# A change to a kernel

A Trainium2 kernel in raw Bass. Each change is traced through the code before it is run; then its result is given, and at the end why.

## The inputs

From the reference program:

~~~python
D_MODEL = 1024
BATCH = 1
SEQ = 1024
DEPTH = 2
DEC_BATCH = 8
DEC_SEQ = 4
PAST_LEN = 4096
PAGE_SIZE = 128
N_A_LAYERS = DEPTH // 2
N_B_LAYERS = DEPTH - N_A_LAYERS
MLSTM_HEADS = 8
MLSTM_DV = D_MODEL // MLSTM_HEADS
MLSTM_DQK = MLSTM_DV // 2
MLSTM_CHUNK = 64
MLSTM_IN = 2 * MLSTM_HEADS * MLSTM_DQK + 2 * MLSTM_HEADS * MLSTM_DV + 2 * MLSTM_HEADS
ATTN_HEAD_DIM = 64
ATTN_Q_HEADS = D_MODEL // ATTN_HEAD_DIM
ATTN_KV_HEADS = 4
ATTN_GROUP = ATTN_Q_HEADS // ATTN_KV_HEADS
WINDOW = 128
N_BUCKETS = 32
MAX_EXACT = N_BUCKETS // 2
MAX_DISTANCE = 128
D_FF = 4 * D_MODEL
EPS = 1e-6
kernel_name = "yoco_mlstm_swa_sink_hybrid_step"
F32 = jnp.float32
_drawn_inputs = setup_inputs
def setup_inputs(seed: int = 0) -> dict:
    key = jax.random.key(seed)
    ks = jax.random.split(key, 24)
    nrm = jax.random.normal
    H, DK, DV = MLSTM_HEADS, MLSTM_DQK, MLSTM_DV
    HQD = ATTN_Q_HEADS * ATTN_HEAD_DIM
    return {
        "x_prompt": nrm(ks[0], (BATCH, SEQ, D_MODEL), F32),
        "x_sample": nrm(ks[1], (DEC_BATCH, DEC_SEQ, D_MODEL), F32),
        "state_C": 0.3 * nrm(ks[2], (N_A_LAYERS, DEC_BATCH, H, DK, DV), F32),
        "state_n": 0.3 * nrm(ks[3], (N_A_LAYERS, DEC_BATCH, H, DK), F32),
        "state_m": 0.5 * nrm(ks[4], (N_A_LAYERS, DEC_BATCH, H), F32),
        "cache_k": nrm(ks[5], (DEC_BATCH, WINDOW, ATTN_KV_HEADS, ATTN_HEAD_DIM), F32),
        "cache_v": nrm(ks[6], (DEC_BATCH, WINDOW, ATTN_KV_HEADS, ATTN_HEAD_DIM), F32),
        "norm_mix": 1.0 + 0.02 * nrm(ks[7], (DEPTH, D_MODEL), F32),
        "norm_ffn": 1.0 + 0.02 * nrm(ks[8], (DEPTH, D_MODEL), F32),
        "w_mlstm_in": nrm(ks[9], (N_A_LAYERS, D_MODEL, MLSTM_IN), F32) * D_MODEL ** -0.5,
        "b_igate": 0.1 * nrm(ks[10], (N_A_LAYERS, H), F32),
        "b_fgate": jnp.linspace(3.0, 6.0, H, dtype=F32)[None, :] + 0.1 * nrm(ks[11], (N_A_LAYERS, H), F32),
        "mlstm_norm": 1.0 + 0.02 * nrm(ks[12], (N_A_LAYERS, H * DV), F32),
        "w_mlstm_out": nrm(ks[13], (N_A_LAYERS, H * DV, D_MODEL), F32) * (H * DV) ** -0.5,
        "kv_norm": 1.0 + 0.02 * nrm(ks[14], (D_MODEL,), F32),
        "w_kv": nrm(ks[15], (D_MODEL, 2 * ATTN_KV_HEADS * ATTN_HEAD_DIM), F32) * D_MODEL ** -0.5,
        "w_q": nrm(ks[16], (N_B_LAYERS, D_MODEL, HQD), F32) * D_MODEL ** -0.5,
        "attn_sinks": 0.5 * nrm(ks[17], (N_B_LAYERS, ATTN_Q_HEADS), F32),
        "w_attn_out": nrm(ks[18], (N_B_LAYERS, HQD, D_MODEL), F32) * HQD ** -0.5,
        "rel_bias": 0.5 * nrm(ks[19], (N_BUCKETS, ATTN_Q_HEADS), F32),
        "w_up": nrm(ks[20], (DEPTH, D_MODEL, D_FF), F32) * D_MODEL ** -0.5,
        "w_down": nrm(ks[21], (DEPTH, D_FF, D_MODEL), F32) * D_FF ** -0.5,
        "final_norm": 1.0 + 0.02 * nrm(ks[22], (D_MODEL,), F32),
    }
def setup_inputs(seed=0):
    import zlib
    import numpy as np
    out = dict(_drawn_inputs(seed))
    spreads = {}
    factors = {'mlstm_norm': 5.324,
     'kv_norm': 22.695,
     'attn_sinks': 35.569,
     'final_norm': 22.609,
     'norm_ffn': 4.111}
    for name, (base, spread) in spreads.items():
        noise = np.random.default_rng([zlib.crc32(name.encode()), seed]).standard_normal(out[name].shape)
        drawn = base * np.exp(spread * noise) if base else spread * noise
        out[name] = __import__('jax').numpy.asarray(drawn.astype(out[name].dtype))
    for name, factor in factors.items():
        out[name] = (out[name] * factor).astype(out[name].dtype)
    return out
~~~

## The kernel

This version passes the check below. Parts that the changes do not touch are left out, as marked.

~~~python
from contextlib import ExitStack
import concourse.bass as bass
from concourse import mybir
F32 = mybir.dt.float32
F32R = mybir.dt.float32r
ALU = mybir.AluOpType
ACT = mybir.ActivationFunctionType
AX_X = mybir.AxisListType.X
P = 128
D = 1024
SEQ = 1024
DEC_B, DEC_S = 8, 4
SAMP = DEC_B * DEC_S
TOK = SEQ + SAMP
# ... lines 15 to 17 left out
HEADS, DK, DV = 8, 64, 128
NPAIR = HEADS // 2
LC = 128
NCH = SEQ // LC
NT = NCH + 1
# ... lines 23 to 40 left out
class At:
    def __init__(self, const, index=None, per=0):
        self.const, self.index, self.per = const, index, per
    def __add__(self, n):
        return At(self.const + n, self.index, self.per)
    def half(self):
        return At(self.const // 2, self.index, self.per // 2)
    def times(self, n):
        return At(self.const * n, self.index, self.per * n)
    @property
    def value(self):
        assert self.const > 0
        return self.place
    @property
    def place(self):
        return self.const if self.index is None else self.index * self.per + self.const
    @property
    def parity(self):
        return self.const % 2
class Links:
    def __init__(self):
        self.n, self.index, self.per = 0, None, 0
# ... lines 63 to 67 left out
        self.index, self.per, self.start = index, per, self.n
# ... lines 69 to 83 left out
def build(nc, io):
    with ExitStack() as ctx:
        def sb(name, shape, dt=F32, where=ctx):
            return where.enter_context(nc.sbuf_tensor(name, shape, dt))
# ... lines 88 to 98 left out
        ident = sb("ident", [P, P])
# ... lines 100 to 104 left out
        s_rows = sb("s_rows", [SAMP, DEC_B])
# ... lines 106 to 110 left out
        phase = ExitStack()
# ... lines 112 to 120 left out
        gate_b = sb("gate_b", [HEADS, TOK], where=phase)
        b_sum = sb("b_sum", [HEADS, TOK], where=phase)
        u_max = sb("u_max", [HEADS, TOK], where=phase)
        quads = sb("quads", [P, TOK], where=phase)
        m_start = sb("m_start", [HEADS, NEND], where=phase)
        m_end = sb("m_end", [HEADS, NEND], where=phase)
        b_last = sb("b_last", [HEADS, NEND], where=phase)
        u_last = sb("u_last", [HEADS, NEND], where=phase)
        rel_aug = sb("rel_aug", [33, QH], where=phase)
        one_hot = sb("one_hot", [33, BAND], where=phase)
        band = sb("band", [QH, BAND], where=phase)
        phase.close()
        phase = ExitStack()
        pair = sb("pair", [P, 6, TOK], where=phase)
        y_hi = sb("y_hi", [P, 2, TOK], F32R, where=phase)
        y_lo = sb("y_lo", [P, 2, TOK], F32R, where=phase)
        c_new = sb("c_new", [P, DEC_B, DV], where=phase)
        c_old = sb("c_old", [P, DEC_B, DV + 1], where=phase)
        kw_b = sb("kw_b", [SAMP, DEC_B, P], where=phase)
        q_b = sb("q_b", [P, DEC_B, SAMP], where=phase)
        c_aug = sb("c_aug", [P, DV + 1], where=phase)
# ... lines 142 to 149 stand in the diff
        h_n = sb("h_n", [P, 2, DV], where=phase)
        small = sb("small", [P, 16], where=phase)
        gain_pair = sb("gain_pair", [P, 2], where=phase)
        decay = sb("decay", [P, NEND], where=phase)
        n_tmp = sb("n_tmp", [P, DEC_B], where=phase)
        tok_pair = sb("tok_pair", [P, NT, 4, 2], where=phase)
        n_out = sb("n_out", [36, P], where=phase)
        tok_all = sb("tok_all", [P, NT, P], where=phase)
        n_cols = sb("n_cols", [P, 36], where=phase)
        n_rows = sb("n_rows", [DEC_B * NPAIR, P], where=phase)
        n_in = sb("n_in", [P, DEC_B * NPAIR], where=phase)
        mx_all = sb("mx_all", [HEADS, TOK + NEND], where=phase)
        phase.close()
        mx_pair = [act_a, act_b]
        phase = ExitStack()
        h_hi = sb("h_hi", [P, 2, 4, TOK], F32R, where=phase)
        h_lo = sb("h_lo", [P, 2, 4, TOK], F32R, where=phase)
        phase.close()
        phase = ExitStack()
        o_hi = sb("o_hi", [P, 4, TOK], F32R, where=phase)
        o_lo = sb("o_lo", [P, 4, TOK], F32R, where=phase)
        k_t = sb("k_t", [P, 2, TOK], where=phase)
        v_tok = sb("v_tok", [P, NT, KVH * HD], where=phase)
# ... lines 173 to 189 left out
        phase = ExitStack()
        y_out = sb("y_out", [P, 2, D], where=phase)
        phase.close()
        acc = ctx.enter_context(nc.psum_tensor("acc", [P, 8, 512], F32))
# ... lines 194 to 199 left out
        def cols(t):
            return slice(t * P, t * P + (P if t < NCH else SAMP))
        def size(t):
            return P if t < NCH else SAMP
# ... lines 204 to 235 left out
        pair_go = sem("pair_go")
# ... lines 237 to 239 left out
        v_ready = sem("v_ready")
# ... lines 241 to 243 left out
        p2_ready = sem("p2_ready")
        i_ready = sem("i_ready")
        p3_ready = sem("p3_ready")
# ... lines 247 to 252 left out
        y_done = sem("y_done")
# ... lines 254 to 277 left out
        t_ready = sem("t_ready")
# ... lines 279 to 296 left out
        def _(sp):
# ... lines 298 to 305 left out
            consts = [(ident[:], io["ident"]), (flip[:], io["flip"]), (gain_rows[0:8, :], io["norm_mix"][0].rearrange("(k p) -> k p", p=P)),
# ... lines 307 to 315 left out
                      (s_batch[:], io["s_batch"]), (s_rows[:], io["s_rows"]),
# ... lines 317 to 320 left out
            for t in range(NT):
                if t >= 2:
                    sp.wait_ge(xt_ready, t - 1)
                src = io["x_prompt"][0, cols(t), :] if t < NCH else io["x_sample"].rearrange("b s d -> (b s) d")
                sp.dma_start(x_in[0:size(t), t % 2, :], src).then_inc(x_loaded[t % 2], 16)
# ... lines 326 to 338 left out
            with sp.Fori(0, NPAIR) as j:
# ... lines 340 to 345 left out
                sp.dma_start(c_old[:, :, 0:DV],
# ... lines 347 to 353 left out
                sp.wait_ge(c_ready, At(NT, j, NT).value)
                sp.dma_start(io["C_prompt"][0, 0, bass.ds(j * 2, 2)].rearrange("e d v -> (e d) v"),
                             c_aug[:, 0:DV]).then_inc(c_out, 16)
# ... lines 357 to 426 left out
            for t in range(NT):
                sp.wait_ge(yt_dve, t + 1)
                sp.wait_ge(yt_act, t + 1)
                dst = io["y_prompt"][0, cols(t), :] if t < NCH else io["y_sample"].rearrange("b s d -> (b s) d")
                sp.dma_start(dst, y_out[0:size(t), t % 2, :]).then_inc(y_written[t % 2], 16)
# ... lines 432 to 440 left out
        def _(act):
            links = Links()
            def split(s, out):
# ... lines 444 to 446 left out
                nc.scalar.activation(w_hi[:, s.parity], w_raw[:, s.parity], ACT.Copy).then_inc(hi_split, 1)
            def prepare(no, norm, k):
# ... lines 449 to 452 left out
                nc.scalar.activation(x_hi[:, k], x_res[:, k], ACT.Copy, scale=g).then_inc(xh_ready, 1)
# ... lines 454 to 461 left out
            act.wait_ge(dve_done, 1)
            nc.scalar.activation(hv[:, :, 0:HEADS], gv[:, :, 0:HEADS], ACT.Copy)
            nc.scalar.activation(hv[:, :, 32:32 + HEADS], gv[:, :, HEADS:2 * HEADS], ACT.Copy).then_inc(hi_split, 1)
            root(0)
            split(At(S_PAIR), None)
            act.wait_ge(gate_arg, 1)
            nc.scalar.activation(gate_b[:], gate_b[:], ACT.Exp).then_inc(act_done, 1)
            act.wait_ge(act_done, links.next)
            nc.scalar.activation(gate_b[:], gate_b[:], ACT.Ln, bias=ones[0:HEADS, 0:1]).then_inc(gate_fun, 1)
            act.wait_ge(gate_arg, 2)
            nc.scalar.activation(quads[32:40, :], gate_b[:], ACT.Exp).then_inc(quads_ready, 1)
            nc.scalar.activation(quads[64:72, :], log_f[:], ACT.Exp).then_inc(quads_ready, 1)
            nc.scalar.activation(quads[96:104, :], b_sum[:], ACT.Exp).then_inc(quads_ready, 1)
            nc.scalar.activation(mx_all[:, TOK:], m_start[:], ACT.Exp).then_inc(quads_ready, 1)
            with nc.allow_non_contiguous_dma(reason="m is 72 numbers"):
                act.dma_start(io["m_prompt"].rearrange("a b h -> h (a b)"), m_end[:, NCH - 1:NCH]).then_inc(m_out, 16)
                act.dma_start(io["m_sample"][0].rearrange("b h -> h b"), m_end[:, NCH:NEND]).then_inc(m_out, 16)
            with act.Fori(0, NPAIR) as j:
                for c in range(6):
                    split(At(S_PAIR + c + 1, j, 8), At(O_PAIR + c, j, 14))
# ... lines 482 to 501 stand in the diff
                    for e in range(2):
                        x = nc.scalar.activation(h_sq[0:n, e], num[0:n, e, 0:DV], ACT.Square,
                                                 scale=small[0:n, 4 + e:5 + e], accum_out=small[0:n, 10 + e:11 + e])
                    x.then_inc(sq_ready, 1)
                act.wait_ge(y_done, At(NT, j, NT).value)
                for e in range(2):
                    nc.scalar.activation(y_hi[:, e], pair[:, 4 + e], ACT.Copy).then_inc(yh_ready, 1)
                split(At(S_PAIR + 7, j, 8), At(O_PAIR + 6, j, 14))
                split(At(S_PAIR + 8, j, 8), At(O_PAIR + 10, j, 14))
            def mlp(layer, after_last):
                hb = 32 * layer
                def up(f, s, o, half):
                    for c in range(4):
                        split(s + (c + 1), o + c)
                        h = f.times(4) + (hb + c)
                        act.wait_ge(out_taken, (o + (c + 1)).value)
                        nc.scalar.activation(act_b[:], act_a[:], ACT.Relu).then_inc(relu_ready, 1)
                        act.wait_ge(act_ready, (h + 1).value)
                        nc.scalar.activation(h_hi[:, half, c], act_a[:], ACT.Copy).then_inc(hh_ready, 1)
                def down(f, s, o, half):
# ... lines 522 to 542 left out
            for gp in range(2):
                with act.Fori(0, 2) as i:
                    for c in range(2):
# ... lines 546 to 557 left out
                        def copy_t(b):
                            u, r = u0 + b, b % 2
                            lo = 1 if b == 0 else 0
                            act.wait_ge(t_ready, (u + 1).value)
                            pt = prob_t[:, r].rearrange("p (e k) q -> p e k q", e=2)
                            at = acc[:, 4 + r].rearrange("p (e k q) -> p e k q", e=2, k=2)
                            nc.scalar.activation(pt[:, :, lo:], at[:, :, lo:], ACT.Copy).then_inc(tc_ready, 1)
# ... lines 565 to 571 left out
                        nc.scalar.activation(o_hi[:, hh, 0:SEQ], q_t[:, 0:SEQ].unsqueeze(1), ACT.Copy).then_inc(oh_ready, 1)
# ... lines 573 to 579 left out
                for h in range(4):
                    x = nc.scalar.activation(o_hi[:, h, SEQ:].rearrange("p (b q) -> p b q", b=DEC_B), ov[:, h], ACT.Copy)
# ... lines 582 to 589 left out
            for t in range(NT):
# ... lines 591 to 593 left out
                nc.scalar.activation(y_out[0:size(t), t % 2, D // 2:], acc[0:size(t), 2 * (t % 3) + 1, :],
                                     ACT.Copy).then_inc(yt_act, 1)
        @block.gpsimd
        def _(pool):
# ... lines 598 to 614 left out
            nc.gpsimd.memset(eps_sum[:], DV * EPS)
            nc.gpsimd.memset(power[:], -0.5).then_inc(pool_done, 1)
            pool.wait_ge(pool_done, links.next)
            with pool.Fori(0, NPAIR) as j:
                links.enter(j, NT)
                for c in range(NT):
                    n, t = size(c), At(c, j, NT)
# ... lines 622 to 630 left out
        def _(dve):
# ... lines 632 to 673 left out
            for t in range(NT):
                dve.wait_ge(xt_ready, t + 1)
                b = 2 * (t % 3)
                for half in range(2):
                    x = V.tensor_copy(x_res[:, 4 * half:4 * half + 4, cols(t)],
                                      acc[:, b + half].rearrange("p (k n) -> p k n", k=4)[:, :, 0:size(t)])
# ... lines 680 to 724 left out
            def per_chunk(dst, in0, row, op):
                for lo, hi, n in ((0, NCH, LC), (NCH, NEND, DEC_S)):
# ... lines 727 to 730 left out
                    r = row[:, lo:hi].unsqueeze(2).to_broadcast([HEADS, hi - lo, n])
# ... lines 732 to 749 left out
            V.memset(v_aug[:], 1.0).then_inc(dve_done, 1)
            dve.wait_ge(dve_done, links.next)
            with dve.Fori(0, NPAIR) as j:
                links.enter(j, PER_PAIR)
                for c in range(6):
                    split(At(S_PAIR + c + 1, j, 8))
                    scaled(At(O_PAIR + c, j, 14), pair[:, c], DK ** -0.5 if c == 1 else None)
                    if c >= 4:
# ... lines 758 to 760 left out
                        V.tensor_scalar(pair[:, c], pair[:, c], 1.0, None, ALU.add).then_inc(dve_done, 1)
                        dve.wait_ge(dve_done, links.next)
                        V.reciprocal(pair[:, c], pair[:, c]).then_inc(dve_done, 1)
# ... lines 764 to 766 left out
                              [:, :, :, bass.ds(j * 2, 2)])
                V.tensor_copy(tok_pair[0:SAMP, NCH], tok_all[0:SAMP, NCH].rearrange("p (q h) -> p q h", q=4)
                              [:, :, bass.ds(j * 2, 2)])
                V.tensor_copy(gain_pair[:], gains[:, bass.ds(j * 2 + HEAD * KD, 2)])
                for e in range(2):
                    own = ident[0:HEADS, bass.ds(j * 2 + e, 1)]
                    V.tensor_scalar(mx_pair[e][0:HEADS, :], mx_all[:, 0:TOK], own, None, ALU.mult)
                    V.tensor_scalar(dec_pair[:, e], mx_all[:, TOK:], own, None, ALU.mult)
                V.tensor_tensor(q_b[:], pair[:, 0, SEQ:].unsqueeze(1).to_broadcast([P, DEC_B, SAMP]), s_batch[:], ALU.mult)
                V.memset(c_aug[:], 0.0)
                dve.wait_ge(c_loaded, At(16, j, 16).value)
                V.tensor_copy(c_old[:, :, DV:], n_in[:].rearrange("p (b j) -> p b j", j=NPAIR)[:, :, bass.ds(j, 1)]
                              ).then_inc(pair_go, 1)
                dve.wait_ge(dec_ready, At(1, j, 1).value)
                V.tensor_copy(decay[:], acc[:, 6, 0:NEND]).then_inc(dve_done, 1)
                dve.wait_ge(dve_done, links.next)
                def exponents(c):
                    n, t = size(c), At(c, j, NT)
                    mask = causal if c < NCH else s_causal
                    dve.wait_ge(p1_ready, (t + 1).value)
# ... lines 787 to 799 stand in the diff
                    n, t = size(c), At(c, j, NT)
                    dve.wait_ge(e_ready, (t + 1).value)
                    V.tensor_tensor(amat[0:n, :, 0:n], acc[0:n, 0:2, 0:n], expd[0:n, :, 0:n], ALU.mult).then_inc(a_ready, 1)
                def update(c):
                    t = At(c, j, NT)
                    dve.wait_ge(p3_ready, (t + 1).value)
                    if c < NCH:
                        V.scalar_tensor_tensor(c_aug[:], c_aug[:], decay[:, c:c + 1], acc[:, 7, 0:DV + 1],
                                               ALU.mult, ALU.add).then_inc(c_ready, 1)
                        return
                    V.tensor_tensor(c_new[:], c_old[:, :, 0:DV],
                                    decay[:, NCH:].unsqueeze(2).to_broadcast([P, DEC_B, DV]), ALU.mult).then_inc(dve_done, 1)
                    dve.wait_ge(dve_done, links.next)
                    V.tensor_tensor(c_new[:], c_new[:], acc[:, 0:2, :].rearrange("p a (b v) -> p (a b) v", v=DV),
                                    ALU.add).then_inc(dve_done, 1)
                    dve.wait_ge(dve_done, links.next)
                    V.tensor_tensor(n_tmp[:], c_old[:, :, DV], decay[:, NCH:], ALU.mult).then_inc(dve_done, 1)
                    dve.wait_ge(dve_done, links.next)
# ... lines 818 to 824 stand in the diff
                                    inter[0:n], ALU.add).then_inc(dve_done, 1)
                    dve.wait_ge(dve_done, links.next)
                    d = num[0:n, :, DV]
                    V.scalar_tensor_tensor(small[0:n, 0:2], d, -1.0, d, ALU.mult, ALU.max).then_inc(dve_done, 1)
                    dve.wait_ge(dve_done, links.next)
# ... lines 830 to 835 stand in the diff
                    dve.wait_ge(dve_done, links.next)
                    for e in range(2):
                        x = V.tensor_scalar(h_n[0:n, e], num[0:n, e, 0:DV], small[0:n, 8 + e:9 + e], None, ALU.mult)
                    x.then_inc(hn_ready, 1)
                def gate(c):
# ... lines 841 to 859 stand in the diff
                for c in range(2):
                    split(At(S_PAIR + 7 + c, j, 8))
                    for m in range(4):
                        add_residual(At(O_PAIR + 6 + 4 * c + m, j, 14), 4 * c + m)
                dve.wait_ge(c_out, At(32, j, 32).value)
                links.leave(NPAIR)
            mark(x_final)
            for k in range(KD):
                prepare(1, FFN0, k)
            dve.wait_ge(n_ready, 1)
            V.tensor_copy(n_out[:], acc[0:36, 7, 0:P]).then_inc(n_done, 1)
            dve.wait_ge(n_written, 32)
            def mlp(layer):
                hb = 32 * layer
                def up(f, s, o, half):
                    for c in range(4):
                        split(s + (c + 1))
                        h = f.times(4) + (hb + c)
                        if h.index is not None or h.const > 0:
                            dve.wait_ge(hl_ready, h.value)
# ... lines 880 to 920 left out
            for gp in range(2):
                dve.wait_ge(att_in, 16 * (1 + 23 * (gp + 1)))
                if gp == 0:
                    V.tensor_scalar(sinks[:], sinks[:], -1.0, None, ALU.mult)
                V.tensor_scalar(sink_rows[:], sink_rows[:], -1.0, None, ALU.mult).then_inc(dve_done, 1)
                dve.wait_ge(dve_done, links.next)
                dve.wait_ge(flip_ready, gp + 1)
                V.tensor_copy(bias[:].rearrange("p (a b) s -> p a (b s)", a=4), acc[:, 0:4, :]).then_inc(flip_taken, 1)
                with dve.Fori(0, 2) as i:
                    links.enter(i, PER_HEADS)
                    for c in range(2):
                        u0 = At(8 * (4 * gp + c), i, 16)
                        o = At(O_ATT + 12 * gp + c, i, 2)
                        split(At(S_ATT + 8 * gp + c + 1, i, 2))
                        scaled(o, q_t[:], HD ** -0.5)
                        dve.wait_ge(out_taken, (o + 1).value)
                        hh = i * 2 + c
                        for r in range(2):
                            V.tensor_copy(stat[:, r, 10:12].unsqueeze(2), sinks[:].rearrange("p (g e h) -> p g e h", g=2, e=2)
                                          [:, gp, :, bass.ds(hh, 1)])
                        V.tensor_copy(q_s[:, bass.ds(hh, 1), :], q_t[:, SEQ:].unsqueeze(1)).then_inc(q_ready, 1)
                        dve.wait_ge(q_ready, At(4 * gp + c + 1, i, 2).value)
                        bview = bias[:].rearrange("p (e h) s -> p e h s", e=2)
                        def maxima(b):
                            u, r, a = u0 + b, b % 2, stat[:, b % 2]
                            lo = WIN if b == 0 else 0
                            dve.wait_ge(s_ready, (u + 1).value)
                            V.tensor_tensor(prob[:, r, :, lo:].unsqueeze(2), acc[:, 2 * r:2 * r + 2, lo:256].unsqueeze(2),
                                            bview[:, :, bass.ds(hh, 1), lo:], ALU.add).then_inc(dve_done, 1)
                            dve.wait_ge(dve_done, links.next)
                            V.tensor_reduce(a[:, 0:2], prob[:, r, :, lo:], AX_X, ALU.max).then_inc(dve_done, 1)
                            dve.wait_ge(dve_done, links.next)
                            V.scalar_tensor_tensor(a[:, 2:4], a[:, 0:2], -1.0, a[:, 10:12], ALU.mult, ALU.min).then_inc(dve_done, 1)
                            dve.wait_ge(dve_done, links.next)
                            V.tensor_tensor(a[:, 4:6], a[:, 2:4], a[:, 10:12], ALU.subtract).then_inc(mx_ready, 1)
                        def probabilities(b):
                            u, r, a = u0 + b, b % 2, stat[:, b % 2]
                            lo = WIN if b == 0 else 0
                            dve.wait_ge(ex_ready, (u + 1).value)
                            V.tensor_tensor(a[:, 0:2], a[:, 6:8], a[:, 8:10], ALU.add).then_inc(dve_done, 1)
                            dve.wait_ge(dve_done, links.next)
                            V.reciprocal(a[:, 0:2], a[:, 0:2]).then_inc(dve_done, 1)
                            dve.wait_ge(dve_done, links.next)
                            for e in range(2):
                                x = V.tensor_scalar(prob[:, r, e, lo:], prob[:, r, e, lo:], a[:, e:e + 1], None, ALU.mult)
                            x.then_inc(pr_ready, 1)
                        def outputs(b):
                            dve.wait_ge(o_ready, (u0 + (b + 1)).value)
                            V.tensor_copy(q_t[:, cols(b)], acc[:, 6 + b % 2, 0:P]).then_inc(o_taken, 1)
# ... lines 970 to 977 left out
                        V.tensor_tensor(o_lo[:, bass.ds(hh, 1), 0:SEQ], q_t[:, 0:SEQ].unsqueeze(1),
# ... lines 979 to 996 left out
                V.scalar_tensor_tensor(a[:, 2:4], a[:, 0:2], -1.0, sink_rows[:].to_broadcast([P, 2]), ALU.mult, ALU.min).then_inc(dve_done, 1)
                dve.wait_ge(dve_done, links.next)
                V.tensor_tensor(a[:, 4:6], a[:, 2:4], sink_rows[:].to_broadcast([P, 2]), ALU.subtract).then_inc(sk_taken, 1)
# ... lines 1000 to 1038 left out
            for t in range(NT):
# ... lines 1040 to 1042 left out
                V.tensor_copy(y_out[0:size(t), t % 2, 0:D // 2], acc[0:size(t), 2 * (t % 3), :]).then_inc(yt_dve, 1)
        @block.tensor
        def _(pe):
            T = nc.tensor
            def slab(s, o, k_chunks, moving, ready=None):
                pe.wait_ge(lo_split, (s + 1).value)
                hi, lo = (w[:, s.parity].rearrange("p (k m) -> p k m", k=k_chunks) for w in (w_hi, w_lo))
                for n in range(D // P // k_chunks):
# ... lines 1051 to 1053 left out
                    for k in range(k_chunks):
# ... lines 1055 to 1058 left out
                        for i, (w, x) in enumerate(((hi, mh), (hi, ml), (lo, mh))):
                            for b in range(TB):
                                last = T.matmul(out[:, b], w[:, k, m], x[:, TN * b:TN * b + TN],
# ... lines 1062 to 1067 left out
            def sum_squares(no):
                pe.wait_ge(ssq_ready, no + 1)
                T.matmul(acc[:, 6, :], ones[:], rstd[:, 0:512], start=True, stop=True)
                T.matmul(acc[:, 7, :], ones[:], rstd[:, 512:1024], start=True, stop=True).then_inc(ssum_ready, 1)
                pe.wait_ge(ssum_taken, no + 1)
                T.matmul(acc[:, 6, 0:TOK - 1024], ones[:], rstd[:, 1024:], start=True, stop=True).then_inc(ssum_ready, 1)
            pe.wait_ge(const_in, 16 * N_CONST)
            pe.wait_ge(dve_done, 1)
            T.transpose(acc[:, 6, 0:7 * KD], gain_rows[:], ident[0:7 * KD, 0:7 * KD])
            T.transpose(acc[:, 6, 64:64 + DEC_B * NPAIR], n_rows[:], ident[0:32, 0:32])
            T.matmul(acc[0:QH, 7, 0:BAND], rel_aug[:], one_hot[:], start=True, stop=True).then_inc(small_ready, 1)
            for t in range(NT):
# ... lines 1080 to 1082 left out
                n, b = size(t), 2 * (t % 3)
                for k in range(KD):
                    x = T.transpose(acc[:, b + k // 4, P * (k % 4):P * (k % 4) + n], x_in[0:n, t % 2, P * k:P * k + P],
                                    ident[0:n, 0:n])
                x.then_inc(xt_ready, 1)
            pe.wait_ge(xt_taken, NT)
            slab(At(0), At(0), KD, normed, prepared(0))
            sum_squares(0)
            pe.wait_ge(quads_ready, 4)
            for t in range(NT):
                n = size(t)
                x = T.transpose(acc[0:n, 3 + t // 4, P * (t % 4):P * (t % 4) + P], quads[:, cols(t)], ident[:])
            x.then_inc(tok_ready, 1)
            pe.wait_ge(tok_taken, 1)
            with pe.Fori(0, NPAIR) as j:
                for c in range(6):
                    slab(At(S_PAIR + c, j, 8), At(O_PAIR + c, j, 14), KD, normed)
                pe.wait_ge(pair_go, At(1, j, 1).value)
                for e in range(2):
                    x = T.matmul(acc[DK * e:DK * e + DK, 6, 0:NEND], ones[0:HEADS, 0:DK], dec_pair[:, e], start=True, stop=True)
                x.then_inc(dec_ready, 1)
                def part1(c):
                    n, t, cc = size(c), At(c, j, NT), cols(c)
                    if c > 0:
                        pe.wait_ge(a_ready, t.value)
                        pe.wait_ge(v_ready, t.value)
                    T.transpose(acc[0:n, 2, 256:256 + P], pair[:, 1, cc], ident[:])
                    for e in range(2):
                        T.transpose(acc[0:n, 3, P * e:P * e + P], pair[:, 2 + e, cc], ident[:])
                    for e in range(2):
                        T.matmul(acc[0:n, 2, P * e:P * e + n], ones[0:HEADS, 0:n], mx_pair[e][0:HEADS, cc], start=True, stop=True)
                    for e in range(2):
                        h = slice(DK * e, DK * e + DK)
                        x = T.matmul(acc[0:n, e, 0:n], pair[h, 1, cc], pair[h, 0, cc], start=True, stop=True)
                    x.then_inc(p1_ready, 1)
                def part2(c):
                    n, t, cc = size(c), At(c, j, NT), cols(c)
                    pe.wait_ge(a_ready, (t + 1).value)
                    pe.wait_ge(v_ready, (t + 1).value)
                    if c > 0:
                        pe.wait_ge(c_ready, t.value)
# ... lines 1124 to 1166 stand in the diff
                         lambda k: (y_hi[:, k], y_lo[:, k]), lambda k: pe.wait_ge(yl_ready, At(k + 1, j, 2).value))
                pe.wait_ge(out_taken, At(14, j, 14).value)
            T.transpose(acc[0:36, 7, 0:P], n_cols[:], ident[:]).then_inc(n_ready, 1)
            pe.wait_ge(n_done, 1)
            def mlp(layer, no, norm_no):
                def up(f, s, o, half):
                    first = f.index is None and f.const == 0
                    for c in range(4):
                        slab(s + c, o + c, KD, normed, prepared(no) if first and c == 0 else None)
                        if first and c == 0:
                            sum_squares(norm_no)
                def down(f, s, o, half):
                    for c in range(4):
                        slab(s + c, o + 2 * c, 4, lambda k: (h_hi[:, half, k], h_lo[:, half, k]),
                             (lambda k: pe.wait_ge(hl_ready, (f.times(4) + (32 * layer + k + 1)).value)) if c == 0 else None)
                walk_mlp(pe, layer, up, down)
            mlp(0, 1, 1)
            slab(At(S_KV), At(O_KV), KD, normed, prepared(2))
            sum_squares(2)
            for c in range(1, 4):
                slab(At(S_KV + c), At(O_KV + c), KD, normed)
            pe.wait_ge(kv_done, 1)
            for t in range(NT):
                n = size(t)
                for g, v in enumerate((act_a, act_b)):
                    at = 256 * (t % 2) + P * g
                    T.transpose(acc[0:n, t // 2, at:at + P], v[:, cols(t)], ident[:])
            for i, t in enumerate((NCH - 1, NCH)):
                n = size(t)
                for g in range(2):
                    at = 256 * i + P * g
                    x = T.transpose(acc[0:n, 5, at:at + P], k_t[:, g, cols(t)], ident[:])
            x.then_inc(kvt_ready, 1)
            pe.wait_ge(kvt_taken, 1)
            for gp in range(2):
# ... lines 1202 to 1204 left out
                for a in range(4):
                    x = T.matmul(acc[:, a], flip[:], bv[:, a], start=True, stop=True)
                x.then_inc(flip_ready, 1)
                pe.wait_ge(flip_taken, gp + 1)
                with pe.Fori(0, 2) as i:
                    for c in range(2):
# ... lines 1211 to 1214 left out
                        def scores(b):
                            r = b % 2
                            lo = WIN if b == 0 else 0
                            if b >= 2:
                                pe.wait_ge(mx_ready, (u0 + (b - 1)).value)
                            for e in range(2):
                                h = slice(HD * e, HD * e + HD)
                                x = T.matmul(acc[:, 2 * r + e, lo:256], q_t[h, cols(b)],
                                             k_t[h, gp, P * b - P + lo:P * b + P], start=True, stop=True)
                            x.then_inc(s_ready, 1)
                        def transposes(b):
                            u, r = u0 + b, b % 2
                            pe.wait_ge(pr_ready, (u + 1).value)
                            if b >= 2:
                                pe.wait_ge(tc_ready, (u + -1).value)
                            for e in range(2):
                                for k in range(1 if b == 0 else 0, 2):
                                    at = P * (2 * e + k)
                                    x = T.transpose(acc[:, 4 + r, at:at + P], prob[:, r, e, P * k:P * k + P], ident[:])
                            x.then_inc(t_ready, 1)
                        def values(b):
                            u, r = u0 + b, b % 2
                            k0 = 1 if b == 0 else 0
                            pe.wait_ge(tc_ready, (u + 1).value)
                            if b >= 2:
                                pe.wait_ge(o_taken, (u + -1).value)
                            for e in range(2):
                                g = HD * (2 * gp + e)
                                for k in range(k0, 2):
# ... lines 1244 to 1252 stand in the diff
                                values(b - 2)
                        pe.wait_ge(o_taken, (u0 + NCH).value)
                for b in range(DEC_B):
                    x = T.transpose(acc[:, b // 4, P * (b % 4):P * (b % 4) + P], k_past[:, b], ident[:])
                x.then_inc(sk_ready, 1)
                pe.wait_ge(sk_taken, 4 * gp + 1)
                for b in range(DEC_B):
                    rows = slice(SAMP * (b % 4), SAMP * (b % 4) + SAMP)
                    T.matmul(acc[rows, 2 + b // 4, 0:WIN], q_m[:, b], kp_t[:, b], start=True, stop=True)
                    x = T.matmul(acc[rows, 2 + b // 4, WIN:SKEY], q_m[:, b], k_t[:, gp, SEQ:], start=True, stop=True)
                x.then_inc(sk_ready, 1)
                pe.wait_ge(sk_taken, 4 * gp + 3)
                for half in range(2):
                    T.transpose(acc[:, 4, P * half:P * half + P], s_prob[:, half, 0:WIN], ident[:])
                    x = T.transpose(acc[0:SAMP, 4, 256 + P * half:256 + P * half + P], s_prob[:, half, WIN:], ident[:])
                x.then_inc(sk_ready, 1)
                pe.wait_ge(sk_taken, 4 * gp + 4)
                for b in range(DEC_B):
                    for e in range(2):
                        out = acc[HD * e:HD * e + HD, 5, 16 * b:16 * b + 16]
                        at = SAMP * (b % 4) + 16 * e
                        T.matmul(out, v_past[:, b, HD * e:HD * e + HD], sp_t[:, b // 4, at:at + 16], start=True, stop=False)
                        g = HD * (2 * gp + e)
                        x = T.matmul(out, v_tok[0:SAMP, NCH, g:g + HD], sp_new[:, b // 4, at:at + 16], start=False, stop=True)
# ... lines 1277 to 1282 left out
            for t in range(NT):
                n, b = size(t), 2 * (t % 3)
# ... lines 1285 to 1287 left out
                for k in range(KD):
                    if t == 0:
                        pe.wait_ge(y_ready, k + 1)
                    x = T.transpose(acc[0:n, b + k // 4, P * (k % 4):P * (k % 4) + P], x_res[:, k, cols(t)], ident[:])
# ... lines 1292 to 1295 left out
_OUTS = [("y_prompt", (1, SEQ, D)), ("y_sample", (DEC_B, DEC_S, D)),
         ("C_prompt", (1, 1, HEADS, DK, DV)), ("n_prompt", (1, 1, HEADS, DK)), ("m_prompt", (1, 1, HEADS)),
         ("k_prompt", (1, WIN, KVH, HD)), ("v_prompt", (1, WIN, KVH, HD)),
         ("C_sample", (1, DEC_B, HEADS, DK, DV)), ("n_sample", (1, DEC_B, HEADS, DK)), ("m_sample", (1, DEC_B, HEADS)),
         ("k_sample", (DEC_B, WIN, KVH, HD)), ("v_sample", (DEC_B, WIN, KVH, HD))]
def _shape_constants():
# ... lines 1302 to 1306 left out
    same = s[:, None] // DEC_S == s[None, :] // DEC_S
# ... lines 1308 to 1317 left out
    return {
        "ident": np.eye(P, dtype=f),
# ... lines 1320 to 1324 left out
        "s_rows": (s[:, None] // DEC_S == np.arange(DEC_B)[None, :]).astype(f),
# ... lines 1326 to 1345 left out
~~~

## The check

Each version is built for the chip and then run in the instruction-level simulator with its race detector on. The run must end, and the outputs must be finite and agree with the reference within bounds. A version can fail by a data race, a semaphore race, a deadlock, NaN or inf, wrong values, a read of memory that it has not written, or a refusal by the build. The simulator fills memory that was never written with NaN and refuses most reads of bytes that still belong to an earlier tile.

## Change 1, to the kernel above

~~~diff
--- before.py
+++ after.py
@@ -142,8 +142,8 @@
         dmat = sb("dmat", [P, 2, LC], where=phase)
         expd = sb("expd", [P, 2, LC], where=phase)
         amat = sb("amat", [P, 2, LC], where=phase)
-        v_aug = sb("v_aug", [P, 2, DV + 1], where=phase)
-        k_w = sb("k_w", [P, P], where=phase)
+        v_aug = sb("v_aug", [P, 2, 2, DV + 1], where=phase)
+        k_w = sb("k_w", [P, 2, P], where=phase)
         inter = sb("inter", [P, 2, DV + 1], where=phase)
         num = sb("num", [P, 2, DV + 1], where=phase)
         h_sq = sb("h_sq", [P, 2, DV], where=phase)
@@ -482,20 +482,25 @@
                     if c >= 4:
                         act.wait_ge(sig_arg, At(c - 3, j, 2).value)
                         nc.scalar.activation(pair[:, c], pair[:, c], ACT.Exp, scale=-1.0).then_inc(sig_exp, 1)
-                for c in range(NT):
+                def values_and_exps(c):
                     n, t = size(c), At(c, j, NT)
                     act.wait_ge(p1_ready, (t + 1).value)
-                    if c > 0:
-                        act.wait_ge(p3_ready, t.value)
-                    if c == 0:
-                        act.wait_ge(pair_go, At(1, j, 1).value)
-                    nc.scalar.activation(v_aug[0:n, :, 0:DV], acc[0:n, 3, 0:2 * DV].rearrange("p (e v) -> p e v", e=2),
+                    if c >= 2:
+                        act.wait_ge(p3_ready, (t + -1).value)
+                    nc.scalar.activation(v_aug[0:n, c % 2, :, 0:DV],
+                                         acc[0:n, 3, 0:2 * DV].rearrange("p (e v) -> p e v", e=2),
                                          ACT.Copy).then_inc(v_ready, 1)
                     act.wait_ge(d_ready, (t + 1).value)
                     nc.scalar.activation(expd[0:n, :, 0:n], dmat[0:n, :, 0:n], ACT.Exp).then_inc(e_ready, 1)
+                act.wait_ge(pair_go, At(1, j, 1).value)
+                values_and_exps(0)
+                for c in range(NT):
+                    n, t = size(c), At(c, j, NT)
+                    if c + 1 < NT:
+                        values_and_exps(c + 1)
                     act.wait_ge(p2_ready, (t + 1).value)
                     for e in range(2):
-                        x = nc.scalar.activation(inter[0:n, e], acc[0:n, 5 + e, 0:DV + 1], ACT.Copy,
+                        x = nc.scalar.activation(inter[0:n, e], acc[0:n, 5, (DV + 1) * e:(DV + 1) * (e + 1)], ACT.Copy,
                                                  scale=tok_pair[0:n, c, 1, e:e + 1])
                     x.then_inc(i_ready, 1)
                     act.wait_ge(nd_ready, (t + 1).value)
@@ -787,13 +792,13 @@
                     for e in range(2):
                         V.scalar_tensor_tensor(dmat[0:n, e, 0:n], acc[0:n, 2, e * P:e * P + n], tok_pair[0:n, c, 0, e:e + 1],
                                                mask[0:n, 0:n], ALU.add, ALU.min)
-                    kw = V.tensor_tensor(k_w[0:n].rearrange("p (e d) -> p e d", e=2),
+                    kw = V.tensor_tensor(k_w[0:n, c % 2].rearrange("p (e d) -> p e d", e=2),
                                          acc[0:n, 2, 256:256 + P].rearrange("p (e d) -> p e d", e=2),
                                          tok_pair[0:n, c, 3].unsqueeze(2).to_broadcast([n, 2, DK]), ALU.mult)
                     if c == NCH:
                         kw.then_inc(dve_done, 1)
                         dve.wait_ge(dve_done, links.next)
-                        kw = V.tensor_tensor(kw_b[:], k_w[0:n].unsqueeze(1).to_broadcast([n, DEC_B, P]),
+                        kw = V.tensor_tensor(kw_b[:], k_w[0:n, c % 2].unsqueeze(1).to_broadcast([n, DEC_B, P]),
                                              s_rows[:].unsqueeze(2).to_broadcast([n, DEC_B, P]), ALU.mult)
                     kw.then_inc(d_ready, 1)
                 def weigh(c):
@@ -818,7 +823,7 @@
                     V.tensor_copy(n_cols[:, bass.ds(j + 32, 1)], c_aug[:, DV:])
                     V.tensor_tensor(n_cols[:, 0:32].rearrange("p (b j) -> p b j", j=NPAIR)[:, :, bass.ds(j, 1)],
                                     n_tmp[:].unsqueeze(2), acc[:, 7, 0:DEC_B].unsqueeze(2), ALU.add).then_inc(c_ready, 1)
-                def normalise(c):
+                def numerators(c):
                     n, t = size(c), At(c, j, NT)
                     dve.wait_ge(i_ready, (t + 1).value)
                     V.tensor_tensor(num[0:n], acc[0:n, 4, 0:2 * DV + 2].rearrange("p (e v) -> p e v", e=2),
@@ -830,6 +835,8 @@
                     V.tensor_tensor(small[0:n, 2:4], small[0:n, 0:2], tok_pair[0:n, c, 2], ALU.max).then_inc(dve_done, 1)
                     dve.wait_ge(dve_done, links.next)
                     V.reciprocal(small[0:n, 4:6], small[0:n, 2:4]).then_inc(nd_ready, 1)
+                def normalise(c):
+                    n, t = size(c), At(c, j, NT)
                     dve.wait_ge(rs_ready, (t + 1).value)
                     V.scalar_tensor_tensor(small[0:n, 8:10], small[0:n, 4:6], DV ** 0.5, small[0:n, 6:8],
                                            ALU.mult, ALU.mult).then_inc(dve_done, 1)
@@ -841,19 +848,22 @@
                     n, t = size(c), At(c, j, NT)
                     dve.wait_ge(p4_ready, (t + 1).value)
                     for e in range(2):
-                        x = V.scalar_tensor_tensor(pair[:, 4 + e, cols(c)], acc[:, 7, 256 + e * P:256 + e * P + n],
+                        x = V.scalar_tensor_tensor(pair[:, 4 + e, cols(c)], acc[:, 6, e * P:e * P + n],
                                                    gain_pair[:, e:e + 1], pair[:, 4 + e, cols(c)], ALU.mult, ALU.mult)
                     x.then_inc(y_done, 1)
                 exponents(0)
                 weigh(0)
                 for c in range(NT):
+                    if c + 1 < NT:
+                        exponents(c + 1)
+                    if c > 0:
+                        gate(c - 1)
+                    numerators(c)
                     update(c)
                     if c + 1 < NT:
-                        exponents(c + 1)
+                        weigh(c + 1)
                     normalise(c)
-                    if c + 1 < NT:
-                        weigh(c + 1)
-                    gate(c)
+                gate(NT - 1)
                 for e in range(2):
                     dve.wait_ge(yh_ready, At(e + 1, j, 2).value)
                     V.tensor_tensor(y_lo[:, e], pair[:, 4 + e], y_hi[:, e].bitcast(F32), ALU.subtract).then_inc(yl_ready, 1)
@@ -1124,43 +1134,45 @@
                         pe.wait_ge(nd_ready, t.value)
                         pe.wait_ge(i_ready, t.value)
                     for e in range(2):
-                        T.matmul(acc[:, 4, (DV + 1) * e:(DV + 1) * (e + 1)], amat[0:n, e], v_aug[0:n, e], start=True, stop=True)
+                        T.matmul(acc[:, 4, (DV + 1) * e:(DV + 1) * (e + 1)], amat[0:n, e], v_aug[0:n, c % 2, e], start=True, stop=True)
                     for e in range(2):
                         h = slice(DK * e, DK * e + DK)
                         if c < NCH:
-                            x = T.matmul(acc[0:n, 5 + e, 0:DV + 1], pair[h, 0, cc], c_aug[h], start=True, stop=True)
+                            x = T.matmul(acc[0:n, 5, (DV + 1) * e:(DV + 1) * (e + 1)], pair[h, 0, cc], c_aug[h], start=True, stop=True)
                             continue
                         for b in range(DEC_B):
-                            x = T.matmul(acc[0:n, 5 + e, 0:DV + 1], q_b[h, b], c_old[h, b], start=(b == 0), stop=(b == DEC_B - 1))
+                            x = T.matmul(acc[0:n, 5, (DV + 1) * e:(DV + 1) * (e + 1)], q_b[h, b], c_old[h, b], start=(b == 0), stop=(b == DEC_B - 1))
                     x.then_inc(p2_ready, 1)
                 def part3(c):
                     n, t = size(c), At(c, j, NT)
                     pe.wait_ge(d_ready, (t + 1).value)
-                    if c > 0:
-                        pe.wait_ge(y_done, t.value)
                     for e in range(2):
                         h = slice(DK * e, DK * e + DK)
                         if c < NCH:
-                            x = T.matmul(acc[h, 7, 0:DV + 1], k_w[0:n, h], v_aug[0:n, e], start=True, stop=True)
+                            x = T.matmul(acc[h, 7, 0:DV + 1], k_w[0:n, c % 2, h], v_aug[0:n, c % 2, e], start=True, stop=True)
                             continue
                         for b in range(DEC_B):
-                            T.matmul(acc[h, b // 4, DV * (b % 4):DV * (b % 4) + DV], kw_b[:, b, h], v_aug[0:n, e, 0:DV],
+                            T.matmul(acc[h, b // 4, DV * (b % 4):DV * (b % 4) + DV], kw_b[:, b, h], v_aug[0:n, c % 2, e, 0:DV],
                                      start=True, stop=True)
-                        x = T.matmul(acc[h, 7, 0:DEC_B], k_w[0:n, h], s_rows[:], start=True, stop=True)
+                        x = T.matmul(acc[h, 7, 0:DEC_B], k_w[0:n, c % 2, h], s_rows[:], start=True, stop=True)
                     x.then_inc(p3_ready, 1)
                 def part4(c):
                     n, t = size(c), At(c, j, NT)
                     pe.wait_ge(hn_ready, (t + 1).value)
+                    if c > 0:
+                        pe.wait_ge(y_done, t.value)
                     for e in range(2):
-                        x = T.transpose(acc[:, 7, 256 + P * e:256 + P * e + P], h_n[:, e], ident[:])
+                        x = T.transpose(acc[:, 6, P * e:P * e + P], h_n[:, e], ident[:])
                     x.then_inc(p4_ready, 1)
                 part1(0)
                 for c in range(NT):
-                    part2(c)
-                    part3(c)
                     if c + 1 < NT:
                         part1(c + 1)
-                    part4(c)
+                    part2(c)
+                    if c > 0:
+                        part4(c - 1)
+                    part3(c)
+                part4(NT - 1)
                 pe.wait_ge(y_done, At(NT, j, NT).value)
                 for c in range(2):
                     slab(At(S_PAIR + 6 + c, j, 8), At(O_PAIR + 6 + 4 * c, j, 14), 2,
@@ -1244,9 +1256,10 @@
                                     x = T.matmul(acc[HD * e:HD * e + HD, 6 + r, 0:P], v_tok[:, b - 1 + k, g:g + HD],
                                                  prob_t[:, r, 2 * e + k], start=(k == k0), stop=(k == 1))
                             x.then_inc(o_ready, 1)
+                        scores(0)
                         for b in range(NCH + 2):
-                            if b < NCH:
-                                scores(b)
+                            if b + 1 < NCH:
+                                scores(b + 1)
                             if 1 <= b <= NCH:
                                 transposes(b - 1)
                             if b >= 2:
~~~

### Trace

**Step 1. Hunks.**
- SBUF: `v_aug` becomes `[P, 2, 2, DV + 1]` and `k_w` becomes `[P, 2, P]`, both with slot `c % 2`.
- ACT: `values_and_exps(c + 1)` runs before `inter` of chunk c. The `p3_ready` wait now starts at c = 2 with value t-1. `inter` reads bank 5, columns 0:258, where it read banks 5 and 6.
- DVE exponents: `k_w` slot.
- DVE: `normalise` is split into `numerators` and `normalise`. `gate` reads bank 6. New order: exponents(c+1), gate(c-1), numerators(c), update(c), weigh(c+1), normalise(c).
- PE parts 2 to 4: slots; both heads' inter-chunk products go to bank 5; part4 goes to bank 6; the `y_done` wait moves from part3 to part4. New order: part1(c+1), part2(c), part4(c-1), part3(c).
- PE attention: `scores(0)` comes before the loop, and `scores(b + 1)` comes ahead of `transposes(b - 1)`.

**Step 2. Space and first writes.** `v_aug` grows by 258 × 4 = 1032 bytes per partition and `k_w` by 512. The phase total cannot be formed from the printed lines. `V.memset(v_aug[:], 1.0)` still covers the ones columns of both slots.

**Step 3. Does the chunk loop deadlock?**
- c = 0: part1(0) gives `p1_ready` 1, exponents(0) gives `d_ready` 1, ACT gives `v_ready` and `e_ready` 1, and weigh(0) gives `a_ready` 1. part1(1) needs `a_ready` and `v_ready` at 1, both available. exponents(1) and `values_and_exps(1)` follow, then part2(0), inter(0), numerators(0), part3(0), update(0), weigh(1) and normalise(0).
- c = 4: part1(5) needs weigh(4), which DVE issued in trip 3. part4(3) needs normalise(3), also trip 3. gate(3) then unblocks numerators(4), while ACT reaches inter(4) after `values_and_exps(5)`, which needs `p3_ready` only through part3(3).
- c = 8: no part1 remains. part4(7), part3(8), part4(8) and `gate(NT - 1)` finish with `y_done` at 9.

No cycle appears.

**Step 4. Are the two slots enough?** ACT writes `v_aug` slot c % 2 after `p3_ready` reaches c-1, so part3(c-2), and part2(c-2) before it, have finished. exponents(c+1) rewrites the `k_w` slot that part3(c-1) read; update(c-1), earlier on DVE, waited for that part3. `amat` is rewritten in weigh(c+1) after numerators(c), whose `i_ready` follows `p2_ready`. `h_n` is rewritten by normalise(c) after gate(c-1) waited on `p4_ready`. These accesses are ordered.

**Step 5. PSUM across engines.** Bank 7: the next part3 comes after part2's `c_ready` wait, so update has read it. Bank 6: part4(c) waits `y_done` at t, so gate(c-1) has read it; the earlier `decay` copy precedes normalise on DVE. Banks 4 and 5: part2 waits for `nd_ready` and `i_ready` at t. Each pair of engines is separated.

**Step 6. PSUM between two matmuls.** The printed old line wrote `acc[0:n, 5 + e, 0:DV + 1]`; the new one writes `acc[0:n, 5, ...]` for both heads. The operands are `pair[h, 0, cc]` and `c_aug[h]` with h = 0:64, then 64:128. These are disjoint row tiles, with the same output partitions and bank. The Trainium skill's PSUM page says different row tiles may not access one bank at the same time, that software must separate them, and that doing so raised a collision on the chip. No semaphore stands between the two matmuls. `scores` and part1's products of `pair[h, 1, cc]` and `pair[h, 0, cc]` still give each head its own bank. The values alone would be right: at c = 8 the e = 0 group of eight is complete before e = 1 starts, so clearing the bits loses no sum. Whether the simulator's detector reports this pair is not shown, so this is a real hazard but not the only support for a verdict.

**Step 7. Attention: score banks.** `scores(b + 1)` writes banks 2r and 2r+1 after `mx_ready` reaches u0 + b, so maxima(b-1), which last read them, is done. The first trips wait for nothing extra. That reuse is closed.

**Step 8. Attention: does anything still protect `prob`?** maxima(b) writes `prob[:, r, :, lo:]` with r = b % 2, and its only wait is `dve.wait_ge(s_ready, (u + 1).value)`. transposes(b-2) reads the same slot. In the old order scores(2) sat in trip 2, after transposes(0) of trip 1. MATMULs complete in program order, so `s_ready` at u0 + 3 implied that transposes(0) had finished. `s_ready` thereby guarded the `prob` slot as well.

New PE order:
- before the loop: scores(0)
- trip 0: scores(1)
- trip 1: scores(2), then transposes(0)
- trip 2: scores(3), transposes(1), values(0)

scores(2) needs only `mx_ready` at u0 + 1, from maxima(0). Its `s_ready` increment therefore no longer covers transposes(0).

**Step 9. Could another wait order maxima(2) after transposes(0)?** The DVE driver loop stands in the left-out lines 970 to 977. probabilities(0) increments `pr_ready`, which starts transposes(0); it does not wait for its end. probabilities(1) waits `ex_ready`, which is not a transpose completion. Only outputs(0) would help, through `o_ready` after values(0) in PE trip 2. Before the change PE's loop paired score b with transpose b-1 and value b-2, so a DVE loop in the matching order has maxima(2) ahead of outputs(0). The exact order is unseen. For b ≥ 3 that same matching order does close the slot: outputs(b-3) precedes maxima(b), and values(b-3) follows transposes(b-2). The gap is b = 2, once per head pair.

In that gap, DVE finishes probabilities(0), finds `s_ready` already at u0 + 3, and overwrites `prob[:, 0]` with raw scores of block 2 while PE reads block 0's probabilities there. `tc_ready` and `t_ready` are waited on by PE and ACT, not by maxima.

**Step 10. Weighing.** The mLSTM pipelining is ordered between engines, but its bank 5 carries two unordered row tiles. In attention, scores moved ahead of the transposes removes the implicit order that kept maxima(2) off `prob` slot 0. The missing order is there on every schedule, whichever access wins. Both findings are of one kind. A hang, a build refusal or NaN has no support in the printed lines. The forecast is a data race, most firmly on `prob` between DVE and PE.

Verdict before the run: it fails with a data race (chance of passing: 8 in 100).

### Result

The version failed with a data race.

~~~text
PsumBankConflict: PSUM bank conflict (core 0): PE WRITE(acc) and the earlier PE WRITE(acc) both use PSUM bank 5, partitions 0-31, and nothing orders them: the earlier instruction is PE instruction #610 and engine PE is only synchronized with PE instructions through #600. PSUM collision: two Tensor Engine matmuls from different row tiles (stationary operands at SBUF partitions 0 and 64, tiling mode 64x128) write the same PSUM bank quadrant (partitions 0-127 and 0-127) without ordering. The PE array runs different row tiles of one tiling mode concurrently; on trn2 this is NRT error 1004 (PSUM_COLLISION) at 4 or more fp32 columns per matmul and silently wrong sums at 1-2 columns.
Prior Instruction I-5703 :  PE Matmult out=[dt.float32@acc_set+2560:[[4096, 128], [1, 129]]] in=[dt.float32@c_aug_set:[[129, 64], [1, 129]], dt.float32@pair_set:[[6336, 64], [1, 128]]] start_tensor_calc=True stop_tensor_calc=True tile_size=(64, 128) tile_position=(0, 0) 
Current Instruction I-5704 :  PE Matmult out=[dt.float32@acc_set+2689:[[4096, 128], [1, 129]]] in=[dt.float32@c_aug_set+8256:[[129, 64], [1, 129]], dt.float32@pair_set+405504:[[6336, 64], [1, 128]]] start_tensor_calc=True stop_tensor_calc=True tile_size=(64, 128) tile_position=(64, 0)  update:S[p2_ready]++1
~~~

## Trying a fix

Step 6 found it: I-5703 and I-5704 (PE #610) are part2's two inter-chunk products, row tiles 0 and 64, both in bank 5. Separate banks 5 and 6 are needed; part4 then returns to bank 7. Steps 8-9 found the likely `prob` gap, mended by transposes before scores.

~~~diff
--- before.py
+++ after.py
@@ -501,5 +501,5 @@
                     act.wait_ge(p2_ready, (t + 1).value)
                     for e in range(2):
-                        x = nc.scalar.activation(inter[0:n, e], acc[0:n, 5, (DV + 1) * e:(DV + 1) * (e + 1)], ACT.Copy,
+                        x = nc.scalar.activation(inter[0:n, e], acc[0:n, 5 + e, 0:DV + 1], ACT.Copy,
                                                  scale=tok_pair[0:n, c, 1, e:e + 1])
                     x.then_inc(i_ready, 1)
@@ -849,5 +849,5 @@
                     dve.wait_ge(p4_ready, (t + 1).value)
                     for e in range(2):
-                        x = V.scalar_tensor_tensor(pair[:, 4 + e, cols(c)], acc[:, 6, e * P:e * P + n],
+                        x = V.scalar_tensor_tensor(pair[:, 4 + e, cols(c)], acc[:, 7, 256 + e * P:256 + e * P + n],
                                                    gain_pair[:, e:e + 1], pair[:, 4 + e, cols(c)], ALU.mult, ALU.mult)
                     x.then_inc(y_done, 1)
@@ -1139,12 +1139,14 @@
                         h = slice(DK * e, DK * e + DK)
                         if c < NCH:
-                            x = T.matmul(acc[0:n, 5, (DV + 1) * e:(DV + 1) * (e + 1)], pair[h, 0, cc], c_aug[h], start=True, stop=True)
+                            x = T.matmul(acc[0:n, 5 + e, 0:DV + 1], pair[h, 0, cc], c_aug[h], start=True, stop=True)
                             continue
                         for b in range(DEC_B):
-                            x = T.matmul(acc[0:n, 5, (DV + 1) * e:(DV + 1) * (e + 1)], q_b[h, b], c_old[h, b], start=(b == 0), stop=(b == DEC_B - 1))
+                            x = T.matmul(acc[0:n, 5 + e, 0:DV + 1], q_b[h, b], c_old[h, b], start=(b == 0), stop=(b == DEC_B - 1))
                     x.then_inc(p2_ready, 1)
                 def part3(c):
                     n, t = size(c), At(c, j, NT)
                     pe.wait_ge(d_ready, (t + 1).value)
+                    if c > 0:
+                        pe.wait_ge(y_done, t.value)
                     for e in range(2):
                         h = slice(DK * e, DK * e + DK)
@@ -1160,8 +1162,6 @@
                     n, t = size(c), At(c, j, NT)
                     pe.wait_ge(hn_ready, (t + 1).value)
-                    if c > 0:
-                        pe.wait_ge(y_done, t.value)
                     for e in range(2):
-                        x = T.transpose(acc[:, 6, P * e:P * e + P], h_n[:, e], ident[:])
+                        x = T.transpose(acc[:, 7, 256 + P * e:256 + P * e + P], h_n[:, e], ident[:])
                     x.then_inc(p4_ready, 1)
                 part1(0)
@@ -1259,8 +1259,8 @@
                         scores(0)
                         for b in range(NCH + 2):
+                            if 1 <= b <= NCH:
+                                transposes(b - 1)
                             if b + 1 < NCH:
                                 scores(b + 1)
-                            if 1 <= b <= NCH:
-                                transposes(b - 1)
                             if b >= 2:
                                 values(b - 2)
~~~

Each head again has its own bank. In bank 7, part4(c-1) follows update(c-1) through `c_ready`, and part3(c) waits for gate(c-1) through `y_done`; that gate needs only the earlier part4(c-1), so no cycle forms. Transposes before scores makes `s_ready` cover the `prob` slot. Semaphore totals and space stay unchanged. The left-out DVE driver and slab banks leave some risk, but a pass is likely. Chance of passing: 87 in 100.

The patched version passed the check.

The pass confirms that a bank per head removes the conflict; no chip ran it. The patch cures it. An explicit order between the products would also do, so "are needed" overstates. "I-5704 (PE #610)": #610 is I-5703. "Needs only the earlier part4(c-1)": gate(c-1) also follows exponents(c+1), hence part1(c+1), earlier on PE. Given up: part3(c) running ahead of gate(c-1), and scores(b+1) ahead of transposes(b-1). The `prob` hunk, resting on left-out DVE lines, was not tested alone.

## Why change 1 failed

The rule comes from the Trainium skill's PSUM page and the message: TensorE matmuls from different row tiles of one tiling mode must not write one PSUM bank and quadrant unordered. Disjoint columns do not help. Before the change, `5 + e` protected these lines, a bank per head.

A chip would be harmed: each matmul writes 129 columns, well over 4, where the page reports error 1004.

The trace in hindsight. The forecast was right, but its first choice of pair was not the one reported. Step 6 decided the case.

Step 10 is false in "most firmly on `prob` between DVE and PE": the reported pair is PE against PE in bank 5, in the mLSTM part, before attention is reached.

Step 6's doubt about the detector is settled: it reports such a pair.

Steps 8 and 9 named a second fault, which no run showed. Step 9 rested on the left-out DVE driver loop. The patched version does not have that fault: scores(b+1) now follows transposes(b-1) on PE, so the `s_ready` count that maxima(b+1) waits for covers the last read of its `prob` slot.

To carry over. When a change packs two heads' matmuls into one PSUM bank, check the start partitions of their stationary operands and their tiling mode: different row tiles of one tiling mode on the same quadrants need separate banks or an explicit order, even at disjoint columns.
